# A change to a kernel

A Trainium2 kernel in Tile for eight cores. Each change is traced through the code before it is run; then its result is given, and at the end why.

## The inputs

From the reference program:

~~~python
D_MODEL = 1024
BATCH = 1
SEQ = 1024
DEPTH = 1
CHUNK = 64
CONV_DIM = 512
CONV_WIDTH = 31
SB_HEADS = 8
SB_HEAD_DIM = 64
SB_DIM = SB_HEADS * SB_HEAD_DIM
Q_BLOCK = 128
N_BRANCH = 2
PEER_HEADS = 8
PEER_KEY_DIM = 256
PEER_HALF = PEER_KEY_DIM // 2
N_KEYS = 128
N_EXPERTS = N_KEYS * N_KEYS
PEER_TOPK = 16
TOKEN_BLOCK = 128
LN_EPS = 1e-5
DEEPNORM_ALPHA = (2.0 * DEPTH) ** 0.25
DEEPNORM_BETA = (8.0 * DEPTH) ** -0.25
COL_CONV = 0
COL_Q = COL_CONV + 2 * CONV_DIM
COL_K = COL_Q + SB_DIM
COL_V = COL_K + SB_DIM
COL_GATE = COL_V + SB_DIM
IN_COLS = COL_GATE + N_BRANCH * D_MODEL
kernel_name = "hybrid_conv_stickbreak_peer_deepnorm"
_drawn_inputs = setup_float32
def setup_float32(seed: int = 0) -> dict:
    key = jax.random.key(0)
    ks = jax.random.split(key, 24)
    L, D = DEPTH, D_MODEL
    f32 = jnp.float32
    nrm = lambda k, shape, s: jax.random.normal(k, shape, f32) * s
    x = jax.random.normal(ks[0], (BATCH, SEQ, D), f32)
    w_in = nrm(ks[1], (L, D, IN_COLS), D ** -0.5)
    col_scale = jnp.ones((IN_COLS,), f32).at[COL_V:COL_GATE].set(DEEPNORM_BETA)
    w_in = w_in * col_scale
    b_in = nrm(ks[2], (L, IN_COLS), 0.02)
    conv_w_dw = nrm(ks[3], (L, CONV_WIDTH, CONV_DIM), CONV_WIDTH ** -0.5)
    conv_b_dw = nrm(ks[4], (L, CONV_DIM), 0.02)
    conv_ln_g = 1.0 + nrm(ks[5], (L, CONV_DIM), 0.02)
    conv_ln_b = nrm(ks[6], (L, CONV_DIM), 0.02)
    conv_w_pw2 = nrm(ks[7], (L, CONV_DIM, D), DEEPNORM_BETA * CONV_DIM ** -0.5)
    conv_b_pw2 = nrm(ks[8], (L, D), 0.02)
    sb_w_o = nrm(ks[9], (L, SB_DIM, D), DEEPNORM_BETA * SB_DIM ** -0.5)
    w_out = nrm(ks[10], (L, D, D), DEEPNORM_BETA * D ** -0.5)
    b_out = nrm(ks[11], (L, D), 0.02)
    ln1_g = 1.0 + nrm(ks[12], (L, D), 0.02)
    ln1_b = nrm(ks[13], (L, D), 0.02)
    peer_w_q = nrm(ks[14], (L, D, PEER_HEADS * PEER_KEY_DIM), D ** -0.5)
    peer_keys_1 = nrm(ks[15], (L, PEER_HEADS, N_KEYS, PEER_HALF), PEER_HALF ** -0.5)
    peer_keys_2 = nrm(ks[16], (L, PEER_HEADS, N_KEYS, PEER_HALF), PEER_HALF ** -0.5)
    peer_u = nrm(ks[17], (L, N_EXPERTS, D), D ** -0.5)
    peer_v = nrm(ks[18], (L, N_EXPERTS, D), DEEPNORM_BETA)
    ln2_g = 1.0 + nrm(ks[19], (L, D), 0.02)
    ln2_b = nrm(ks[20], (L, D), 0.02)
    return {"x": x, "w_in": w_in, "b_in": b_in,
            "conv_w_dw": conv_w_dw, "conv_b_dw": conv_b_dw,
            "conv_ln_g": conv_ln_g, "conv_ln_b": conv_ln_b,
            "conv_w_pw2": conv_w_pw2, "conv_b_pw2": conv_b_pw2,
            "sb_w_o": sb_w_o, "w_out": w_out, "b_out": b_out,
            "ln1_g": ln1_g, "ln1_b": ln1_b,
            "peer_w_q": peer_w_q, "peer_keys_1": peer_keys_1, "peer_keys_2": peer_keys_2,
            "peer_u": peer_u, "peer_v": peer_v,
            "ln2_g": ln2_g, "ln2_b": ln2_b}
def setup_float32(seed=0):
    import zlib
    import numpy as np
    out = dict(_drawn_inputs(seed))
    spreads = {}
    factors = {'b_in': 3.204,
     'conv_b_dw': 3.484,
     'conv_ln_g': 4.199,
     'conv_ln_b': 4.323,
     'conv_b_pw2': 2.834,
     'ln2_g': 2.836,
     'ln2_b': 2.949}
    for name, (base, spread) in spreads.items():
        noise = np.random.default_rng([zlib.crc32(name.encode()), seed]).standard_normal(out[name].shape)
        drawn = base * np.exp(spread * noise) if base else spread * noise
        out[name] = __import__('jax').numpy.asarray(drawn.astype(out[name].dtype))
    for name, factor in factors.items():
        out[name] = (out[name] * factor).astype(out[name].dtype)
    return out
def setup_inputs():
    return {k: jnp.asarray(v).astype(jnp.bfloat16) for k, v in setup_float32(0).items()}
~~~

## The kernel

This version passes the check below. Parts that the changes do not touch are left out, as marked.

~~~python
import concourse.bass as bass
from concourse import mybir
from concourse.masks import make_identity
from concourse.kernels.custom_comms.mesh import (
    tile_mesh_allgather_device,
    tile_mesh_alltoall_device,
)
BF = mybir.dt.bfloat16
F32 = mybir.dt.float32
I32 = mybir.dt.int32
ALU = mybir.AluOpType
AF = mybir.ActivationFunctionType
GROUPS = [list(range(8))]
ALPHA = 2.0 ** 0.25
EPS = 1e-5
KB = 1024
CORES = ("core_a", "core_b", "hbm")
def input_shard_spec():
    return {
        "conv_w_dw": (None, None, CORES),
        "conv_b_dw": (None, CORES),
        "peer_u": (None, CORES, None),
        "peer_v": (None, CORES, None),
    }
def kernel(tc, ins, outs):
# ... lines 26 to 30 left out
    arena = tc.alloc_tile_pool(name="arena", bufs=1)
    cst = tc.alloc_tile_pool(name="cst", bufs=1)
    pp = tc.alloc_tile_pool(name="pp", bufs=1, space=bass.MemoryType.PSUM)
    def at(shape, dt, off, name):
        return arena.tile(shape, dt, name=name, offset=off)
    def ps_g(name="pg"):
        return pp.tile([128, 512], F32, name=name, tag="g", bufs=2)
    def ps_o(name="po"):
        return pp.tile([128, 512], F32, name=name, tag="o", bufs=2)
    def ps_z(name="pz"):
        return pp.tile([128, 512], F32, name=name, tag="z", bufs=2)
    def ps_a(name):
        return pp.tile([128, 512], F32, name=name, tag="a", bufs=1)
    def ps_t(shape, name="pt", tag="t"):
        return pp.tile(shape, BF, name=name, tag=tag, bufs={"t": 1, "a": 1, "o": 2, "g": 2}[tag])
    class Region:
        def __init__(self, base, limit):
            self.off, self.limit, self.map = base, limit, {}
        def tile(self, shape, dt, name, bufs=1):
            if name not in self.map:
                n = mybir.dt.size(dt)
                for d in shape[1:]:
                    n *= d
                n = (n + 31) // 32 * 32
                self.map[name] = self.off
                self.off += n * bufs
                assert self.off <= self.limit, (name, self.off / KB)
            return arena.tile(shape, dt, name=name, tag=name, offset=self.map[name], bufs=bufs)
    RA = Region(120 * KB, 157 * KB)
    RT = Region(136 * KB, 157 * KB)
    RR = Region(136 * KB, 157 * KB)
    RP = Region(157 * KB, 165 * KB)
    RB = Region(165 * KB, 190 * KB)
    RS = Region(96 * KB, 120 * KB)
    UT = at([128, 8, 2048], BF, 0, "UT")
    for nm, n in (("fA1", 2048), ("fB1", 2048), ("fD1", 2048), ("h11", 2048)):
        RB.map[nm] = RB.off
        RB.off += n
    wgc = at([128, 8, 256], BF, RB.map["fA1"], "wgc")
    gsend = [at([128, 8, 2, 64], BF, RB.map[nm], f"gsend{c}") for c, nm in enumerate(("fD1", "h11"))]
    xsb = at([128, 8, 1024], BF, 32 * KB, "xsb")
    xT = at([128, 8, 1024], BF, 48 * KB, "xT")
    wout = at([128, 8, 1024], BF, 64 * KB, "wout")
    wpo = [at([128, 4, 1024], BF, (80 + 8 * b) * KB, f"wpo{b}") for b in range(2)]
    wc = RA.tile([128, 8, 320], BF, name="wc")
    xr = x.rearrange("(n p) d -> p n d", p=128)
    wr = w_in.rearrange("(k p) c -> p k c", p=128)
    for n in range(2):
        nc.sync.dma_start(out=xsb[:, n, :], in_=xr[:, n, :])
    for s in (2, 3):
        nc.sync.dma_start(out=wc[:, :, 64 * s:64 * s + 64], in_=wr[:, :, bass.ds(pid * 64 + 512 * s, 64)])
    for n in range(2, 4):
# ... lines 83 to 86 left out
    rows = cst.tile([65, 2048], BF, name="rows")
    nc.vector.memset(rows[:], 0.0)
    for dup in range(2):
        nc.gpsimd.dma_start(out=rows[64:65, 320 + 64 * dup:384 + 64 * dup], in_=ins["conv_b_dw"][:, :])
    nc.gpsimd.dma_start(out=rows[64:65, 448:704], in_=ins["b_in"][:, bass.ds(pid * 256 + 2560, 256)])
    nc.gpsimd.dma_start(out=rows[32:33, 0:1024], in_=ins["conv_b_pw2"][:, :])
    RE = Region(148 * KB + 512, 157 * KB)
    borow = RE.tile([1, 1024], BF, name="borow")
    nc.gpsimd.dma_start(out=borow[:], in_=ins["b_out"][:, :])
    e0 = cst.tile([65, 128], BF, name="e0")
    e1 = cst.tile([65, 64], BF, name="e1")
    e12 = cst.tile([65, 64], BF, name="e12")
    e2 = cst.tile([65, 512], BF, name="e2")
# ... lines 100 to 103 left out
    vecs = cst.tile([64, 128], BF, name="vecs")
    nc.vector.memset(vecs[:], 0.0)
    nc.sync.dma_start(out=rows[64:65, 0:320].rearrange("o (s c) -> o s c", s=5), in_=ins["b_in"][:, 0:2560].rearrange("o (s c) -> o s c", s=5)[:, :, bass.ds(pid * 64, 64)])
    nc.sync.dma_start(out=vecs[0:8, :], in_=ins["ln1_g"][0].rearrange("(k p) -> k p", p=128))
    nc.sync.dma_start(out=vecs[8:16, :], in_=ins["ln1_b"][0].rearrange("(k p) -> k p", p=128))
    nc.sync.dma_start(out=vecs[16:24, 0:64], in_=ins["conv_ln_g"][0].rearrange("(k p) -> k p", p=64))
    nc.sync.dma_start(out=vecs[24:32, 0:64], in_=ins["conv_ln_b"][0].rearrange("(k p) -> k p", p=64))
    nc.sync.dma_start(out=vecs[32:63, 0:64], in_=ins["conv_w_dw"][0])
    for n in range(4, 8):
        nc.sync.dma_start(out=xsb[:, n, :], in_=xr[:, n, :])
    xo = at([128, 1024], BF, 96 * KB, "xo")
    for c in range(2):
        nc.sync.dma_start(out=xo[64 * c:64 * c + 64, :], in_=x[bass.ds(pid * 64 + 512 * c, 64), :])
    warm = cst.tile([128, 1], F32, name="warm")
    nc.gpsimd.memset(warm[:], 0.0)
    nc.scalar.activation(out=warm[:], in_=warm[:], func=AF.Sigmoid)
    bulk_dmas = []
    def bulk(dst, src):
        d = nc.sync.dma_start(out=dst, in_=src)
        bulk_dmas.append(d)
        if len(bulk_dmas) > 2:
            tc.add_manual_dep(
                d.ins, bulk_dmas[-3].ins.name,
                mybir.DependencyInfo(mybir.DependencyClass.Sync, mybir.DependencyReason.DATA), reason="bulk load pacing")
    def behind(inst, prev):
        tc.add_manual_dep(
            inst.ins, prev.ins.name,
            mybir.DependencyInfo(mybir.DependencyClass.NoSync, mybir.DependencyReason.DATA), reason="issue order")
    def load_proj_w():
        for br, src in ((1, ins["sb_w_o"][0]), (0, ins["conv_w_pw2"][0])):
            sr = src.rearrange("(k p) n -> p k n", p=128)
            for hf in range(2):
                bulk(wpo[br][:, 2 * hf:2 * hf + 2, :], sr[:, 2 * hf:2 * hf + 2, :])
        wor = ins["w_out"][0].rearrange("(k p) n -> p k n", p=128)
        for hf in range(4):
            bulk(wout[:, 2 * hf:2 * hf + 2, :], wor[:, 2 * hf:2 * hf + 2, :])
    def load_wq():
        sr = ins["peer_w_q"][0].rearrange("(k p) c -> p k c", p=128)
        for k in range(8):
            bulk(wq[k][:], sr[:, k])
    ur = ins["peer_u"][0].rearrange("(i p) d -> p i d", p=128)
    ident = cst.tile([128, 128], BF, name="ident")
    make_identity(nc, ident[:])
    maskneg = cst.tile([128, 128], BF, name="maskneg")
    nc.gpsimd.memset(maskneg[:], 0.0)
    nc.gpsimd.affine_select(out=maskneg[:], in_=maskneg[:], pattern=[[-1, 128]], compare_op=ALU.is_gt, fill=-1e30, base=0, channel_multiplier=1)
    iota_i = cst.tile([128, 128], I32, name="iota_i")
    nc.gpsimd.iota(iota_i[:], [[1, 128]], base=0, channel_multiplier=0)
    TCH = 8
    iota_r = cst.tile([128, 128, TCH], BF, name="iota_r")
    nc.gpsimd.iota(iota_r[:], [[1, 128], [0, TCH]], base=0, channel_multiplier=0, allow_small_or_imprecise_dtypes=True)
    ones_c = cst.tile([64, 64], BF, name="ones_c")
    nc.gpsimd.memset(ones_c[:], 1.0 / 512)
    ones_d = cst.tile([128, 128], BF, name="ones_d")
    nc.gpsimd.memset(ones_d[:], 1.0 / 1024)
    sel = cst.tile([128, 4, 64], BF, name="sel")
# ... lines 160 to 170 left out
    vT = cst.tile([128, 64], F32, name="vT")
    vTb = cst.tile([128, 64], BF, name="vTb")
    cgh = cst.tile([64, 16], F32, name="cgh")
    dg = cst.tile([128, 16, 128], BF, name="dg")
    def vectors():
        pt = ps_t([128, 64])
        nc.tensor.transpose(out=pt[:], in_=vecs[:], identity=ident[0:64, 0:64])
        nc.vector.tensor_copy(vT[:], pt[:])
        nc.vector.tensor_copy(vTb[:], pt[:])
        nc.vector.tensor_scalar(out=cgh[:], in0=vT[0:64, 16:32], scalar1=0.5, scalar2=None, op0=ALU.mult)
        idb = ident[0:64, 0:64].unsqueeze(1)
        for pi, po, j0, j1, tap in ((0, 0, 0, 16, 32), (1, 0, 0, 15, 33), (0, 1, 1, 16, 33), (1, 1, 0, 16, 32)):
            n = j1 - j0
            nc.gpsimd.tensor_tensor(
                out=dg[64 * pi:64 * pi + 64, j0:j1, 64 * po:64 * po + 64], in0=idb.to_broadcast([64, n, 64]),
                in1=vTb[0:64, tap:tap + 2 * n - 1:2].unsqueeze(2).to_broadcast([64, n, 64]), op=ALU.mult)
    def xpose8(dst, src_fn, eng, tag="t"):
        p = ps_t([128, 8, 128], tag=tag)
        for k in range(8):
            nc.tensor.transpose(out=p[:, k, :], in_=src_fn(k), identity=ident[:])
        if eng == "v":
            nc.vector.tensor_copy(dst, p[:])
        else:
            nc.scalar.copy(dst, p[:])
    qT = RA.tile([64, 1024], BF, name="qT")
    kT = RA.tile([64, 1024], BF, name="kT")
    vS = RA.tile([128, 8, 64], BF, name="vS")
    nc.gpsimd.memset(dg[64:128, 15, 0:64], 0.0)
    nc.gpsimd.memset(dg[0:64, 0, 64:128], 0.0)
    hT2 = RA.tile([128, 1056], BF, name="hT2")
    nc.gpsimd.memset(hT2[:, 0:30], 0.0)
    nc.gpsimd.memset(hT2[:, 1052:1056], 0.0)
    comb = [RP.tile([128, 512], BF, name=f"comb{c}") for c in range(2)]
    P = [RA.tile([128, 1032], F32, f"P{i}") for i in range(2)]
    for i in range(2):
        nc.gpsimd.memset(P[i][:, 0:1], 1.0)
    def px(n, eng, tag):
        xpose8(xT[:, :, 128 * n:128 * n + 128], lambda k: xsb[:, n, 128 * k:128 * k + 128], eng, tag)
    def proj_qk(c):
        cs = slice(512 * c, 512 * c + 512)
        pq = ps_g("pqk")
        for k in range(8):
            nc.tensor.matmul(pq[:], lhsT=wc[:, k, 128:256], rhs=xT[:, k, cs], start=(k == 0), stop=False)
        nc.tensor.matmul(pq[:], lhsT=rows[:, 128:256], rhs=e2[:], start=False, stop=True)
        nc.vector.tensor_scalar(out=qT[:, cs], in0=pq[0:64, :], scalar1=0.125, scalar2=None, op0=ALU.mult)
        nc.scalar.copy(kT[:, cs], pq[64:128, :])
    def proj_v(c):
        pv = ps_g("pv")
        for b in range(4):
            o = pv[:, 64 * b:64 * b + 64]
            for k in range(8):
                nc.tensor.matmul(o, lhsT=xT[:, k, 512 * c + 128 * b:512 * c + 128 * b + 128], rhs=wc[:, k, 256:320], start=(k == 0), stop=False)
            nc.tensor.matmul(o, lhsT=e2[:, 0:128], rhs=rows[:, 256:320], start=False, stop=True)
        nc.vector.tensor_copy(vS[:, 4 * c:4 * c + 4, :], pv[:, 0:256].rearrange("p (b d) -> p b d", b=4))
    def proj_glu(c):
        cs = slice(512 * c, 512 * c + 512)
        pa = ps_g("pag")
        for k in range(8):
            nc.tensor.matmul(pa[:], lhsT=wc[:, k, 0:128], rhs=xT[:, k, cs], start=(k == 0), stop=False)
        nc.tensor.matmul(pa[:], lhsT=rows[:, 0:128], rhs=e2[:], start=False, stop=True)
        sg = RA.tile([128, 512], F32, name="att", bufs=2)[0:64]
        nc.scalar.activation(out=sg[:], in_=pa[64:128, :], func=AF.Sigmoid)
        nc.vector.tensor_tensor(out=hT2[0:64, 30 + 512 * c:542 + 512 * c], in0=pa[0:64, :], in1=sg[:], op=ALU.mult)
        nc.vector.tensor_tensor(out=hT2[64:128, 29 + 512 * c:541 + 512 * c], in0=pa[0:64, :], in1=sg[:], op=ALU.mult)
    cst_ = {}
    def conv(c, j0, j1):
        if j0 == 0:
            cst_[c] = ps_g("pconv")[:, 0:256]
        pc = cst_[c]
        for j in range(j0, j1):
            o = 512 * c + 2 * j
            nc.tensor.matmul(pc, lhsT=dg[:, j, :], rhs=hT2[:, o:o + 511:2], start=(j == 0), stop=False)
        if j1 == 16:
            nc.tensor.matmul(pc, lhsT=rows[:, 320:448], rhs=e2[:, 0:256], start=False, stop=True)
            for par in range(2):
                nc.scalar.copy(comb[c][0:64, par:512:2], pc[64 * par:64 * par + 64, :])
    ast = {}
    sst = {}
    def Z(qb):
        n = 128 * (qb + 1)
        a_rev = RA.tile([128, 1024], F32, "a_rev", bufs=2)
        lq = qT[:, 128 * qb:128 * qb + 128]
        for s in range(0, n, 512):
            w = min(512, n - s)
            last = s + w == n
            z = ps_z("z")
            nc.tensor.matmul(z[:, 0:w], lhsT=lq, rhs=kT[:, s:s + w], start=True, stop=not last)
            if last:
                nc.tensor.matmul(z[:, w - 128:w], lhsT=ident[:], rhs=maskneg[:], start=False, stop=True)
            nc.scalar.activation(out=a_rev[:, n - s - w:n - s][:, ::-1], in_=z[:, 0:w], func=AF.Sigmoid, scale=-1.0)
        ast[qb] = a_rev
    def S(qb):
        n, a_rev = 128 * (qb + 1), ast[qb]
        Pt = P[qb % 2]
        sst[qb] = nc.vector.tensor_tensor_scan(out=Pt[:, 1:n + 1], data0=a_rev[:, 0:n], data1=a_rev[:, 0:n], initial=1.0, op0=ALU.mult, op1=ALU.bypass)
        att = RA.tile([128, 1024], BF, name="att", bufs=2)
        nc.vector.tensor_tensor(out=att[:, 0:n][:, ::-1], in0=Pt[:, 0:n], in1=Pt[:, 1:n + 1], op=ALU.subtract)
        ast[qb] = att
    def T(qb):
        att = ast[qb]
        pt = ps_t([128, 8, 128], "patt", "a")
        for b in range(qb + 1):
            nc.tensor.transpose(out=pt[:, b, :], in_=att[:, 128 * b:128 * b + 128], identity=ident[:])
        attT = RA.tile([128, 8, 128], BF, name="attT", bufs=2)
        nc.scalar.copy(attT[:, 0:qb + 1, :], pt[:, 0:qb + 1, :])
        ast[qb] = attT
    def O(qb):
        c, qo, attT = qb // 4, 128 * (qb % 4), ast[qb]
        po = pp.tile([128, 512], F32, name="po", tag="a", bufs=1)
        for b in range(qb + 1):
            nc.tensor.matmul(po[64:128, 0:128], lhsT=vS[:, b, :], rhs=attT[:, b, :], start=(b == 0), stop=(b == qb))
        nc.scalar.copy(comb[c][64:128, qo:qo + 128], po[64:128, 0:128])
    recv = [RP.tile([128, 8, 64], BF, name=f"recv{c}") for c in range(2)]
    def a2a1(c):
        tile_mesh_alltoall_device(tc, recv[c][:], comb[c][:].rearrange("p (s t) -> p s t", s=8), replica_groups=GROUPS)
    xTo = RB.tile([128, 8, 128], BF, name="xTo")
    gT = [RB.tile([128, 8, 2, 64], BF, name=f"gT{c}") for c in range(2)]
    def own_x():
        xpose8(xTo[:], lambda k: xo[:, 128 * k:128 * k + 128], "a", "o")
    def gates(c, mm):
        pg = ps_g("pgate")
        for k in range(8):
            nc.tensor.matmul(pg[:], lhsT=wgc[:, k, 128 * mm:128 * mm + 128], rhs=xT[:, k, 512 * c:512 * c + 512], start=(k == 0), stop=False)
        nc.tensor.matmul(pg[:], lhsT=rows[:, 448 + 128 * mm:576 + 128 * mm], rhs=e2[:], start=False, stop=True)
        nc.scalar.activation(out=gsend[c][:, :, mm, :], in_=pg[:].rearrange("p (s t) -> p s t", s=8), func=AF.Sigmoid)
    def a2a_gates(c):
        tile_mesh_alltoall_device(
            tc, gT[c][:].rearrange("p r m t -> p r (m t)"), gsend[c][:].rearrange("p s m t -> p s (m t)"), replica_groups=GROUPS)
    keysT = cst.tile([128, 16, 128], BF, name="keysT")
    kst = []
    def load_keys():
        kraw = at([128, 8, 2, 128], BF, RB.map["fA1"], "kraw")[:]
        bulk(kraw[:, :, 0, :], ins["peer_keys_1"][0].rearrange("h k d -> k h d"))
        bulk(kraw[:, :, 1, :], ins["peer_keys_2"][0].rearrange("h k d -> k h d"))
        kst.append(kraw)
    def keys(q):
        kraw = kst[0]
        xpose8(keysT[:, 8 * q:8 * q + 8, :], lambda k: kraw[:, 4 * q + k // 2, k % 2, :], "a")
    ust = {}
    def load_u(qs):
        for q in qs:
            t = at([128, 4, 1024], BF, (112, 96, 104, 112)[q] * KB, f"u{q}")[:]
            for hf in range(2):
                bulk(t[:, 2 * hf:2 * hf + 2, :], ur[:, 4 * q + 2 * hf:4 * q + 2 * hf + 2, :])
            ust[q] = t
    def U(i, eng, tag):
        xpose8(UT[:, :, 128 * i:128 * i + 128], lambda k: ust[i // 4][:, i % 4, 128 * k:128 * k + 128], eng, tag)
    rsR = {"c": RB, "1": RB, "2": RR}
    def rsqrt(v, shape, tag, between=()):
        y = rsR[tag].tile(shape, F32, name="rs_y" + tag)
        t = rsR[tag].tile(shape, F32, name="rs_t" + tag)
        between = list(between)
        def fill():
            if between:
                between.pop(0)()
        yi = y[:].bitcast(I32)
        nc.vector.tensor_scalar(out=yi, in0=v.bitcast(I32), scalar1=1, scalar2=None, op0=ALU.arith_shift_right)
        fill()
        nc.vector.tensor_scalar(out=yi, in0=yi, scalar1=-1.0, scalar2=float(0x5F3759DF), op0=ALU.mult, op1=ALU.add)
        fill()
        for _ in range(2):
            nc.vector.scalar_tensor_tensor(out=t[:], in0=y[:], scalar=-0.5, in1=y[:], op0=ALU.mult, op1=ALU.mult)
            fill()
            nc.vector.tensor_tensor(out=t[:], in0=t[:], in1=v, op=ALU.mult)
            fill()
            nc.vector.scalar_tensor_tensor(out=y[:], in0=t[:], scalar=1.5, in1=y[:], op0=ALU.add, op1=ALU.mult)
        return y
    def bc(ap, n):
        return ap.unsqueeze(1).to_broadcast([ap.shape[0], n, ap.shape[1]])
    def bcl(ap, n):
        return ap.unsqueeze(2).to_broadcast([ap.shape[0], ap.shape[1], n])
    x1hi = [RP.tile([128, 8, 64], BF, name=f"x1hi{c}") for c in range(2)]
    x1lo = [RP.tile([128, 8, 64], BF, name=f"x1lo{c}") for c in range(2)]
    zkeep = {}
    bst = {}
    class Half:
        def __init__(self, c):
            self.c = c
            self.cs = slice(64 * c, 64 * c + 64)
        def f(self, x):
            return RB.tile([128, 8, 64], F32, name=f"f{x}{self.c}")
        def h(self):
            return RB.tile([128, 8, 64], BF, name=f"h1{self.c}", bufs=2)
        def mean_c(self):
            hc = recv[self.c][0:64, :, :]
            pm = ps_o("pm")
            for r in range(8):
                nc.tensor.matmul(pm[0:64, 0:64], lhsT=ones_c[:], rhs=hc[:, r, :], start=(r == 0), stop=(r == 7))
            self.zc = self.f("A")[0:64]
            nc.vector.tensor_tensor(out=self.zc[:], in0=hc, in1=bc(pm[0:64, 0:64], 8), op=ALU.subtract)
            self.sq = self.h()[0:64]
            nc.vector.tensor_tensor(out=self.sq[:], in0=self.zc[:], in1=self.zc[:], op=ALU.mult)
        def var_c(self):
            pv = ps_o("pvar")
            for r in range(8):
                nc.tensor.matmul(pv[0:64, 0:64], lhsT=ones_c[:], rhs=self.sq[:, r, :], start=(r == 0), stop=(r == 7))
            var = RB.tile([64, 64], F32, name="varc")
            nc.vector.tensor_scalar(out=var[:], in0=pv[0:64, 0:64], scalar1=EPS, scalar2=None, op0=ALU.add)
            rs = rsqrt(var[:], [64, 64], "c")
            zc = self.zc
            nc.vector.tensor_tensor(out=zc[:], in0=zc[:], in1=bc(rs[:], 8), op=ALU.mult)
            nc.vector.tensor_tensor(out=zc[:], in0=zc[:], in1=bcl(cgh[:, 0:8], 64), op=ALU.mult)
            nc.vector.tensor_tensor(out=zc[:], in0=zc[:], in1=bcl(cgh[:, 8:16], 64), op=ALU.add)
        def silu(self):
            zc = self.zc
            th = self.f("B")[0:64]
            nc.scalar.activation(out=th[:], in_=zc[:], func=AF.Tanh)
            self.sc = self.h()[:, 0:4, :]
            for par in range(2):
                nc.vector.scalar_tensor_tensor(
                    out=self.sc[64 * par:64 * par + 64], in0=th[:, par:8:2, :], scalar=1.0, in1=zc[:, par:8:2, :], op0=ALU.add, op1=ALU.mult)
        def heads(self):
            self.ao = RB.tile([128, 4, 64], BF, name=f"ao{self.c}")
            for par in range(2):
                nc.scalar.copy(self.ao[64 * par:64 * par + 64], recv[self.c][64:128, par:8:2, :])
        def py(self, br):
            p = ps_o("py")
            src = self.ao if br else self.sc
            for m in range(8):
                o = p[:, 64 * m:64 * m + 64]
                if br == 0:
                    nc.tensor.matmul(o, lhsT=rows[:, 128 * m:128 * m + 128], rhs=e1[:], start=True, stop=False)
                for k in range(4):
                    nc.tensor.matmul(o, lhsT=wpo[br][:, k, 128 * m:128 * m + 128], rhs=src[:, k, :], start=(br == 1 and k == 0), stop=(k == 3))
            self.p = p
        def gated(self, br):
            t = self.f("D" if br else "A")
            nc.vector.scalar_tensor_tensor(
                out=t[:], in0=self.p[:].rearrange("p (m t) -> p m t", m=8), scalar=1.0 / ALPHA,
                in1=gT[self.c][:, 4 * br:4 * br + 4].rearrange("p r m t -> p (r m) t"), op0=ALU.mult, op1=ALU.mult)
            if br:
                self.t2 = t
            else:
                self.pre = self.h()
                nc.vector.tensor_tensor(out=self.pre[:], in0=t[:], in1=self.t2[:], op=ALU.add)
        def residual(self):
            self.pz = ps_o("pzz")
            for m in range(8):
                o = self.pz[:, 64 * m:64 * m + 64]
                nc.tensor.matmul(o, lhsT=ident[:], rhs=xTo[:, m, self.cs], start=(m == 0), stop=False)
                nc.tensor.matmul(o, lhsT=rows[:, 1024 + 128 * m:1152 + 128 * m], rhs=e12[:], start=False, stop=False)
        def mix(self):
            for m in range(8):
                o = self.pz[:, 64 * m:64 * m + 64]
                for k in range(8):
                    nc.tensor.matmul(o, lhsT=wout[:, k, 128 * m:128 * m + 128], rhs=self.pre[:, k, :], start=False, stop=(m == 7 and k == 7))
            self.pz3 = self.pz[:].rearrange("p (m t) -> p m t", m=8)
            self.zb = self.h()
            nc.scalar.copy(self.zb[:], self.pz3)
        def mean_1(self):
            pm = ps_o("pm1")
            for m in range(8):
                nc.tensor.matmul(pm[:, 0:64], lhsT=ones_d[:], rhs=self.zb[:, m, :], start=(m == 0), stop=(m == 7))
            mean = RB.tile([128, 64], F32, name="mean1")
            nc.vector.tensor_copy(mean[:], pm[:, 0:64])
            self.z1 = self.f("A")
            nc.vector.tensor_tensor(out=self.z1[:], in0=self.pz3, in1=bc(mean[:], 8), op=ALU.subtract)
            self.sq1 = self.h()
            nc.vector.tensor_tensor(out=self.sq1[:], in0=self.z1[:], in1=self.z1[:], op=ALU.mult)
        def var_1(self):
            z1 = self.z1
            pv = ps_o("pv1")
            for m in range(8):
                nc.tensor.matmul(pv[:, 0:64], lhsT=ones_d[:], rhs=self.sq1[:, m, :], start=(m == 0), stop=(m == 7))
            var = RB.tile([128, 64], F32, name="var1")
            nc.vector.tensor_scalar(out=var[:], in0=pv[:, 0:64], scalar1=EPS / ALPHA ** 2, scalar2=None, op0=ALU.add)
            rs = rsqrt(var[:], [128, 64], "1")
            nc.vector.tensor_tensor(out=z1[:], in0=z1[:], in1=bc(rs[:], 8), op=ALU.mult)
            nc.vector.tensor_tensor(out=z1[:], in0=z1[:], in1=bcl(vT[:, 0:8], 64), op=ALU.mult)
            nc.vector.tensor_tensor(out=x1hi[self.c][:], in0=z1[:], in1=bcl(vT[:, 8:16], 64), op=ALU.add)
            zkeep[self.c] = z1
    def residual_lo(c):
        z1 = zkeep[c]
        lo = nc.vector.tensor_tensor(out=z1[:], in0=z1[:], in1=bcl(vT[:, 8:16], 64), op=ALU.add)
        behind(lo, sst[7])
        nc.vector.tensor_tensor(out=x1lo[c][:], in0=z1[:], in1=x1hi[c][:], op=ALU.subtract)
    x1all = [at([128, 8, 512], BF, (120 + 8 * c) * KB, f"x1all{c}") for c in range(2)]
    def ag_x1(c):
        tile_mesh_allgather_device(tc, x1all[c][:], x1hi[c][:].rearrange("p k t -> p (k t)"), "R p f -> S p R f", replica_groups=GROUPS)
    wq = [at([128, 2048], BF, (32 + 4 * k) * KB, f"wq{k}") for k in range(8)]
    NC_ = 50
    tst = {}
    def topk_q(c):
        qTb = RT.tile([128, 16, 64], BF, name="qTb")
        qTl = RT.tile([128, 16, 64], BF, name="qTl")
        for hf in range(2):
            pq = ps_o("pq")
            for mm in range(8):
                m = 8 * hf + mm
                for k in range(8):
                    nc.tensor.matmul(pq[:, 64 * mm:64 * mm + 64], lhsT=wq[k][:, 128 * m:128 * m + 128], rhs=x1hi[c][:, k, :], start=(k == 0), stop=(k == 7))
            pq3 = pq[:].rearrange("p (m t) -> p m t", m=8)
            nc.scalar.copy(qTb[:, 8 * hf:8 * hf + 8, :], pq3)
            nc.vector.tensor_tensor(out=qTl[:, 8 * hf:8 * hf + 8, :], in0=pq3, in1=qTb[:, 8 * hf:8 * hf + 8, :], op=ALU.subtract)
        tst[c] = qTb, qTl, [None, None]
    def topk_scores(c, s):
        qTb, qTl, v = tst[c]
        ps = ps_a("psc")
        for h in range(8):
            hg, hl = h // 4, h % 4
            nc.tensor.matmul(ps[64 * hg:64 * hg + 64, 128 * hl:128 * hl + 128], lhsT=qTb[:, 2 * h + s, :], rhs=keysT[:, 2 * h + s, :], start=True, stop=False)
            nc.tensor.matmul(ps[64 * hg:64 * hg + 64, 128 * hl:128 * hl + 128], lhsT=qTl[:, 2 * h + s, :], rhs=keysT[:, 2 * h + s, :], start=False, stop=True)
        pk = RT.tile([128, 4, 128], F32, name="pk")
        nc.vector.scalar_tensor_tensor(
            out=pk[:].bitcast(I32), in0=ps[:].bitcast(I32).rearrange("p (h k) -> p h k", h=4), scalar=-128,
            in1=iota_i[:].unsqueeze(1).to_broadcast([128, 4, 128]), op0=ALU.bitwise_and, op1=ALU.bitwise_or)
        vv = RT.tile([128, 4, 16], F32, name=f"vv{s}")
        for hl in range(4):
            tmp = RT.tile([128, 128], F32, name="tmpk", bufs=2)
            nc.vector.max(out=vv[:, hl, 0:8], in_=pk[:, hl, :])
            nc.vector.match_replace(out=tmp[:], in_to_replace=vv[:, hl, 0:8], in_values=pk[:, hl, :], imm_value=-3e38)
            nc.vector.max(out=vv[:, hl, 8:16], in_=tmp[:])
        v[s] = vv
    def topk_rest(c):
        v = tst[c][2]
        ii = RT.tile([128, 2, 4, 16], I32, name="ii")
        fi = RT.tile([128, 2, 4, 16], F32, name="fi")
        for s in range(2):
            nc.vector.tensor_scalar(out=ii[:, s], in0=v[s][:].bitcast(I32), scalar1=127, scalar2=None, op0=ALU.bitwise_and)
            nc.vector.tensor_scalar(out=fi[:, s], in0=ii[:, s], scalar1=float(131072 if s == 0 else 1024), scalar2=None, op0=ALU.mult)
        cs = RT.tile([128, 4, NC_], F32, name="cs")
        ci = RT.tile([128, 4, NC_], F32, name="ci")
        o = 0
        for r in range(9):
            n = 16 // (r + 1) if r < 8 else 8
            for eng, dst, a, b in ((nc.vector, cs, v[0][:], v[1][:]), (nc.vector, ci, fi[:, 0], fi[:, 1])):
                if r < 8:
                    i0, i1 = a[:, :, r:r + 1].to_broadcast([128, 4, n]), b[:, :, 0:n]
                else:
                    i0, i1 = a[:, :, 8:16], b[:, :, 0:1].to_broadcast([128, 4, 8])
                eng.tensor_tensor(out=dst[:, :, o:o + n], in0=i0, in1=i1, op=ALU.add)
            o += n
        assert o == NC_
        def top16(dst, src, low):
            for hl in range(4):
                tmp = RT.tile([128, NC_], F32, name="tmpc", bufs=2)
                nc.vector.max(out=dst[:, hl, 0:8], in_=src[:, hl, :])
                nc.vector.match_replace(out=tmp[:], in_to_replace=dst[:, hl, 0:8], in_values=src[:, hl, :], imm_value=low)
                nc.vector.max(out=dst[:, hl, 8:16], in_=tmp[:])
        m16 = RT.tile([128, 4, 16], F32, name="m16")
        top16(m16, cs, -3e38)
        d = RT.tile([128, 4, NC_], F32, name="dd")
        nc.vector.tensor_tensor(out=d[:], in0=cs[:], in1=m16[:, :, 0:1].to_broadcast([128, 4, NC_]), op=ALU.subtract)
        nc.scalar.activation(out=d[:], in_=d[:], func=AF.Exp)
        nc.vector.tensor_scalar(out=d[:], in0=d[:], scalar1=1023.0, scalar2=8388608.0, op0=ALU.mult, op1=ALU.add)
        nc.vector.scalar_tensor_tensor(out=d[:], in0=d[:], scalar=8388608.0, in1=ci[:], op0=ALU.subtract, op1=ALU.add)
        mk = RT.tile([128, 4, NC_], F32, name="mk")
        nc.vector.tensor_tensor(out=mk[:], in0=cs[:], in1=m16[:, :, 15:16].to_broadcast([128, 4, NC_]), op=ALU.is_ge)
        nc.vector.tensor_tensor(out=d[:], in0=d[:], in1=mk[:], op=ALU.mult)
        k16 = RT.tile([128, 4, 16], F32, name="k16")
        top16(k16, d, -1.0)
        ki = RT.tile([128, 64], I32, name="ki")
        nc.vector.tensor_copy(ki[:], k16[:].rearrange("p h r -> p (h r)"))
        dec = RT.tile([128, 3, 64], I32, name="dec")
        nc.vector.tensor_scalar(out=dec[:, 0], in0=ki[:], scalar1=17, scalar2=None, op0=ALU.arith_shift_right)
        nc.vector.tensor_scalar(out=dec[:, 1], in0=ki[:], scalar1=10, scalar2=127, op0=ALU.arith_shift_right, op1=ALU.bitwise_and)
        nc.vector.tensor_scalar(out=dec[:, 2], in0=ki[:], scalar1=1023, scalar2=None, op0=ALU.bitwise_and)
        sel3 = RT.tile([128, 3, 64], BF, name="sel3")
        nc.vector.tensor_copy(sel3[:, 0:2], dec[:, 0:2])
        gf = RT.tile([128, 4, 16], F32, name="gf")
        nc.vector.tensor_copy(gf[:].rearrange("p h r -> p (h r)"), dec[:, 2])
        gs = RT.tile([128, 4], F32, name="gs")
        nc.vector.reduce_sum(out=gs[:], in_=gf[:], axis=mybir.AxisListType.X)
        nc.vector.reciprocal(out=gs[:], in_=gs[:])
        nc.vector.tensor_tensor(out=sel3[:, 2].rearrange("p (h r) -> p h r", h=4), in0=gf[:], in1=bcl(gs[:], 16), op=ALU.mult)
        pt = ps_t([128, 3, 64], "psel")
        for a in range(3):
            for hg in range(2):
                rws = slice(64 * hg, 64 * hg + 64)
                nc.tensor.transpose(out=pt[rws, a, :], in_=sel3[rws, a, :], identity=ident[rws, rws])
        idxT = RT.tile([128, 3, 64], BF, name="idxT", bufs=2)
        nc.scalar.copy(idxT[:], pt[:])
        return idxT
    def topk(c):
        topk_q(c)
        topk_scores(c, 0)
        topk_scores(c, 1)
        return topk_rest(c)
    GTs = [at([128, 8, 1024], BF, 32 * KB, f"GT{c}") for c in range(2)]
    Gsb = [at([128, 128, 64], BF, 48 * KB, f"Gsb{c}") for c in range(2)]
    RO = Region(112 * KB, 120 * KB)
    def build_g(c, idxT):
        for t0 in range(0, 64, TCH):
            ohs = []
            for a in range(2):
                oh = RO.tile([128, 128, TCH], BF, name=f"oh{a}", bufs=2)
                nc.vector.tensor_tensor(out=oh[:], in0=iota_r[:], in1=bc(idxT[:, a, t0:t0 + TCH], 128), op=ALU.is_equal)
                if a == 0:
                    nc.vector.tensor_tensor(out=oh[:], in0=oh[:], in1=bc(idxT[:, 2, t0:t0 + TCH], 128), op=ALU.mult)
                ohs.append(oh)
            for u in range(0, TCH, 4):
                pg = ps_g("pG")
                for t in range(4):
                    nc.tensor.matmul(pg[:, 128 * t:128 * t + 128], lhsT=ohs[1][:, :, u + t], rhs=ohs[0][:, :, u + t], start=True, stop=True)
                nc.scalar.copy(Gsb[c][:, :, t0 + u:t0 + u + 4].rearrange("p i t -> p t i"), pg[:].rearrange("p (t i) -> p t i", t=4))
    def a2a_g(c):
        tile_mesh_alltoall_device(tc, GTs[c][:], Gsb[c][:].rearrange("p (s i) t -> p s (i t)", s=8), replica_groups=GROUPS)
    act = [[at([128, 8, 512], BF, (b + 8 * h) * KB, f"act{b}{h}") for h in range(2)] for b in (96, 165)]
    def mm1(c, units=range(16)):
        for i in units:
            pa = ps_z("pmm1")
            for k in range(8):
                nc.tensor.matmul(pa[:], lhsT=UT[:, k, 128 * i:128 * i + 128], rhs=x1all[c][:, :, 64 * k:64 * k + 64], start=(k == 0), stop=(k == 7))
            nc.scalar.activation(
                out=act[c][i // 8][:, i % 8, :].rearrange("p (m r t) -> p r m t", m=4, r=8),
                in_=pa[:].rearrange("p (r m t) -> p r m t", r=8, m=4), func=AF.Gelu)
    def ga(c):
        for i in range(16):
            a = act[c][i // 8][:, i % 8, :].rearrange("p (m r t) -> p m r t", m=4, r=8)
            g = GTs[c][:, :, 64 * i:64 * i + 64].rearrange("p r (m t) -> p m r t", m=4)
            (nc.gpsimd if i % 4 == 3 else nc.vector).tensor_tensor(out=a, in0=a, in1=g, op=ALU.mult)
    V = at([128, 16, 1024], BF, 64 * KB, "V")
    def load_v():
        vr = ins["peer_v"][0].rearrange("(i p) d -> p i d", p=128)
        for q in range(4):
            bulk(V[:, 4 * q:4 * q + 4, :], vr[:, 4 * q:4 * q + 4, :])
    redr = {}
    def mm2(c, ms=range(4), hook=None):
        for m in ms:
            red = RR.tile([128, 1024], BF, name="red", bufs=2)
            for hf in range(2):
                po = ps_z("pmm2")
                for i in range(16):
                    lhsT = act[c][i // 8][:, i % 8, 128 * m:128 * m + 128]
                    nc.tensor.matmul(po[:], lhsT=lhsT, rhs=V[:, i, 512 * hf:512 * hf + 512], start=(i == 0), stop=(i == 15))
                if hf == 0:
                    nc.scalar.mul(red[:, 0:512], po[:], 1.0 / ALPHA)
                    if hook is not None:
                        hook()
                else:
                    nc.scalar.mul(red[:, 512:768], po[:, 0:256], 1.0 / ALPHA)
                    nc.vector.tensor_scalar(out=red[:, 768:1024], in0=po[:, 256:512], scalar1=1.0 / ALPHA, scalar2=None, op0=ALU.mult)
            rr = RR.tile([128, 1024], BF, name="rr", bufs=4)
            tile_mesh_alltoall_device(tc, rr[:], red[:], "R (S p) f -> S (R p) f", {"p": 16}, replica_groups=GROUPS)
            redr[c, m] = rr
    g2 = at([64, 1024], BF, 157 * KB, "g2")
    b2 = at([64, 1024], BF, 159 * KB, "b2")
    def load_ln2():
        nc.sync.dma_start(out=g2[:], in_=ins["ln2_g"][0:1, :].to_broadcast([64, 1024]))
        nc.sync.dma_start(out=b2[:], in_=ins["ln2_b"][0:1, :].to_broadcast([64, 1024]))
    class Final:
        def __init__(self, c, m0, m1, base, ps=ps_o):
            self.ps = ps
            self.a = c, m0, m1, base
            self.n, self.t0 = 16 * (m1 - m0), 16 * m0
# ... lines 616 to 624 left out
        def sums(self):
            c, m0, m1, _ = self.a
            n, t0 = self.n, self.t0
            self.st = RR.tile([64, 2, 6], F32, name="st", bufs=2)
            for hf in range(2):
                o = self.f[hf]
                for m in range(m0, m1):
                    nc.tensor.matmul(o[0:n, :], lhsT=sel[:, m, t0:t0 + n], rhs=redr[c, m][:, 512 * hf:512 * hf + 512], start=False, stop=(m == m1 - 1))
                nc.vector.bn_stats(out=self.st[0:n, hf, :], in_=o[0:n, :])
        def norm(self):
            c, m0, m1, base = self.a
            n, t0, st, f = self.n, self.t0, self.st, self.f
            mv = RR.tile([64, 2], F32, name="mv", bufs=2)
            nc.vector.bn_aggr(out=mv[0:n], in_=st[0:n])
            y = RR.tile([64, 1024], F32, name="y")
            yb = RR.tile([64, 1024], BF, name="yb", bufs=2)
            def centre(q):
                cols = slice(256 * q, 256 * q + 256)
                nc.vector.scalar_tensor_tensor(
                    out=y[0:n, cols], in0=f[q // 2][0:n, 256 * (q % 2):256 * (q % 2) + 256], scalar=mv[0:n, 0:1],
                    in1=g2[0:n, cols], op0=ALU.subtract, op1=ALU.mult)
            var = RR.tile([64, 1], F32, name="var2")
            nc.vector.tensor_scalar(out=var[0:n], in0=mv[0:n, 1:2], scalar1=EPS / ALPHA ** 2, scalar2=None, op0=ALU.add)
            rs = rsqrt(var[0:n], [n, 1], "2", [lambda q=q: centre(q) for q in range(4)])
            nc.vector.scalar_tensor_tensor(out=yb[0:n], in0=y[0:n], scalar=rs[:], in1=b2[0:n], op0=ALU.mult, op1=ALU.add)
            self.yb = yb
        def gather(self):
            c, m0, m1, base = self.a
            n, t0, yb = self.n, self.t0, self.yb
            oall = at([n, 8, 1024], BF, base * KB, f"oall{c}{m0}")
            tile_mesh_allgather_device(tc, oall[:], yb[0:n], "R p f -> S p R f", replica_groups=GROUPS)
            q = 8 * 16 // n if n > 16 else 8
            for r in range(0, 8, q):
                dst = out[0, 512 * c:512 * c + 512, :].rearrange("(r t) d -> t r d", t=64)[t0:t0 + n, r:r + q, :]
                nc.sync.dma_start(out=dst, in_=oall[:, r:r + q, :])
    def final(c, m0, m1, base):
        f = Final(c, m0, m1, base)
        f.rows_of_x1()
        f.sums()
        f.norm()
        f.gather()
    boaf = RE.tile([1, 1024], F32, name="boaf")
    boh = RE.tile([1, 1024], BF, name="boh")
    nc.vector.tensor_scalar(out=boaf[:], in0=borow[:], scalar1=1.0 / ALPHA, scalar2=None, op0=ALU.mult)
    nc.vector.tensor_copy(boh[:], boaf[:])
    nc.vector.tensor_copy(rows[32:33, 1024:2048], boh[:])
    nc.vector.tensor_tensor(out=rows[64:65, 1024:2048], in0=boaf[:], in1=boh[:], op=ALU.subtract)
    load_proj_w()
    b0, b1 = Half(0), Half(1)
    ET = mybir.EngineType
    with tc.manual_schedule(engines={ET.PE, ET.Activation, ET.DVE}):
        for n in range(4):
            px(n, "va"[n % 2], "oto"[n % 3])
        proj_qk(0)
        vectors()
        proj_v(0)
        proj_glu(0)
        Z(0)
        S(0)
        Z(1)
        own_x()
        px(4, "v", "t")
        T(0)
        S(1)
        Z(2)
        px(5, "a", "t")
        O(0)
        T(1)
        S(2)
        Z(3)
        px(6, "v", "t")
        O(1)
        conv(0, 0, 8)
        T(2)
        S(3)
        px(7, "a", "o")
        O(2)
        conv(0, 8, 16)
        T(3)
        O(3)
        a2a1(0)
        gates(0, 0)
        gates(0, 1)
        a2a_gates(0)
        b0.mean_c()
        b0.heads()
        proj_qk(1)
        b0.var_c()
        b0.py(1)
        proj_v(1)
        proj_glu(1)
        load_u((0, 1, 2))
        load_wq()
        gates(1, 0)
        b0.silu()
        b0.gated(1)
        Z(4)
        b0.py(0)
        S(4)
        gates(1, 1)
        a2a_gates(1)
        b0.residual()
        b0.gated(0)
        U(0, "a", "t")
        b0.mix()
        Z(5)
        S(5)
        T(4)
        U(1, "a", "t")
        b0.mean_1()
        O(4)
        conv(1, 0, 8)
        U(2, "a", "t")
        b0.var_1()
        ag_x1(0)
        U(3, "a", "g")
        conv(1, 8, 16)
        T(5)
        U(4, "a", "t")
        load_u((3,))
        load_keys()
        Z(6)
        O(5)
        S(6)
        U(5, "a", "g")
        U(6, "a", "t")
        Z(7)
        S(7)
        topk_q(0)
        T(6)
        U(7, "a", "g")
        O(6)
        U(8, "v", "t")
        U(9, "a", "g")
        T(7)
        U(10, "v", "t")
        O(7)
        a2a1(1)
        keys(0)
        keys(1)
        mm1(0, [0])
        topk_scores(0, 0)
        U(11, "a", "g")
        mm1(0, [1])
        U(12, "v", "t")
        mm1(0, [2])
        U(13, "a", "g")
        topk_scores(0, 1)
        mm1(0, [3])
        U(14, "a", "t")
        U(15, "a", "g")
        b1.mean_c()
        b1.heads()
        mm1(0, [4])
        b1.var_c()
        b1.py(1)
        mm1(0, [5, 6])
        b1.silu()
        b1.gated(1)
        mm1(0, [7])
        b1.py(0)
        b1.residual()
        b1.gated(0)
        mm1(0, [8])
        b1.mix()
        mm1(0, [9])
        b1.mean_1()
        mm1(0, [10])
        b1.var_1()
        ag_x1(1)
    topk_idx = [topk_rest(0)]
    build_g(0, topk_idx[0])
    a2a_g(0)
    residual_lo(0)
    topk_idx.append(topk(1))
    residual_lo(1)
    load_v()
    load_ln2()
    mm1(0, range(11, 16))
    build_g(1, topk_idx[1])
    mm1(1)
    ga(0)
    a2a_g(1)
    mm2(0)
    ga(1)
# ... lines 810 to 834 left out
~~~

## The check

Each version is built for the chip and then run in the instruction-level simulator with its race detector on. The run must end, and the outputs must be finite and agree with the reference within bounds. A version can fail by a data race, a semaphore race, a deadlock, NaN or inf, wrong values, a read of memory that it has not written, or a refusal by the build. The simulator fills memory that was never written with NaN and refuses most reads of bytes that still belong to an earlier tile. Tile gives a tile its slot at its first write; tiles of one tag take their slots in the order in which the code first writes them, while other ready work may be reordered; a deadlock over slots is found when the kernel is built.

## Change 1, to the kernel above

~~~diff
--- before.py
+++ after.py
@@ -73,6 +73,8 @@
     wout = at([128, 8, 1024], BF, 64 * KB, "wout")
     wpo = [at([128, 4, 1024], BF, (80 + 8 * b) * KB, f"wpo{b}") for b in range(2)]
     wc = RA.tile([128, 8, 320], BF, name="wc")
+    hT2 = RA.tile([128, 1056], BF, name="hT2")
+    RA.off = 128 * KB
     xr = x.rearrange("(n p) d -> p n d", p=128)
     wr = w_in.rearrange("(k p) c -> p k c", p=128)
     for n in range(2):
@@ -111,7 +113,7 @@
     nc.sync.dma_start(out=vecs[32:63, 0:64], in_=ins["conv_w_dw"][0])
     for n in range(4, 8):
         nc.sync.dma_start(out=xsb[:, n, :], in_=xr[:, n, :])
-    xo = at([128, 1024], BF, 96 * KB, "xo")
+    xo = at([128, 1024], BF, 112 * KB, "xo")
     for c in range(2):
         nc.sync.dma_start(out=xo[64 * c:64 * c + 64, :], in_=x[bass.ds(pid * 64 + 512 * c, 64), :])
     warm = cst.tile([128, 1], F32, name="warm")
@@ -137,9 +139,9 @@
         wor = ins["w_out"][0].rearrange("(k p) n -> p k n", p=128)
         for hf in range(4):
             bulk(wout[:, 2 * hf:2 * hf + 2, :], wor[:, 2 * hf:2 * hf + 2, :])
-    def load_wq():
+    def load_wq(ks):
         sr = ins["peer_w_q"][0].rearrange("(k p) c -> p k c", p=128)
-        for k in range(8):
+        for k in ks:
             bulk(wq[k][:], sr[:, k])
     ur = ins["peer_u"][0].rearrange("(i p) d -> p i d", p=128)
     ident = cst.tile([128, 128], BF, name="ident")
@@ -194,10 +196,9 @@
             nc.scalar.copy(dst, p[:])
     qT = RA.tile([64, 1024], BF, name="qT")
     kT = RA.tile([64, 1024], BF, name="kT")
-    vS = RA.tile([128, 8, 64], BF, name="vS")
+    vS = at([128, 8, 64], BF, 164 * KB, "vS")
     nc.gpsimd.memset(dg[64:128, 15, 0:64], 0.0)
     nc.gpsimd.memset(dg[0:64, 0, 64:128], 0.0)
-    hT2 = RA.tile([128, 1056], BF, name="hT2")
     nc.gpsimd.memset(hT2[:, 0:30], 0.0)
     nc.gpsimd.memset(hT2[:, 1052:1056], 0.0)
     comb = [RP.tile([128, 512], BF, name=f"comb{c}") for c in range(2)]
@@ -212,7 +213,10 @@
         for k in range(8):
             nc.tensor.matmul(pq[:], lhsT=wc[:, k, 128:256], rhs=xT[:, k, cs], start=(k == 0), stop=False)
         nc.tensor.matmul(pq[:], lhsT=rows[:, 128:256], rhs=e2[:], start=False, stop=True)
-        nc.vector.tensor_scalar(out=qT[:, cs], in0=pq[0:64, :], scalar1=0.125, scalar2=None, op0=ALU.mult)
+        if c == 0:
+            nc.vector.tensor_scalar(out=qT[:, cs], in0=pq[0:64, :], scalar1=0.125, scalar2=None, op0=ALU.mult)
+        else:
+            nc.scalar.mul(qT[:, cs], pq[0:64, :], 0.125)
         nc.scalar.copy(kT[:, cs], pq[64:128, :])
     def proj_v(c):
         pv = ps_g("pv")
@@ -221,7 +225,8 @@
             for k in range(8):
                 nc.tensor.matmul(o, lhsT=xT[:, k, 512 * c + 128 * b:512 * c + 128 * b + 128], rhs=wc[:, k, 256:320], start=(k == 0), stop=False)
             nc.tensor.matmul(o, lhsT=e2[:, 0:128], rhs=rows[:, 256:320], start=False, stop=True)
-        nc.vector.tensor_copy(vS[:, 4 * c:4 * c + 4, :], pv[:, 0:256].rearrange("p (b d) -> p b d", b=4))
+        (nc.scalar.copy if c else nc.vector.tensor_copy)(vS[:, 4 * c:4 * c + 4, :], pv[:, 0:256].rearrange("p (b d) -> p b d", b=4))
+    glu = {}
     def proj_glu(c):
         cs = slice(512 * c, 512 * c + 512)
         pa = ps_g("pag")
@@ -230,6 +235,9 @@
         nc.tensor.matmul(pa[:], lhsT=rows[:, 0:128], rhs=e2[:], start=False, stop=True)
         sg = RA.tile([128, 512], F32, name="att", bufs=2)[0:64]
         nc.scalar.activation(out=sg[:], in_=pa[64:128, :], func=AF.Sigmoid)
+        glu[c] = pa, sg
+    def glu_mul(c):
+        pa, sg = glu[c]
         nc.vector.tensor_tensor(out=hT2[0:64, 30 + 512 * c:542 + 512 * c], in0=pa[0:64, :], in1=sg[:], op=ALU.mult)
         nc.vector.tensor_tensor(out=hT2[64:128, 29 + 512 * c:541 + 512 * c], in0=pa[0:64, :], in1=sg[:], op=ALU.mult)
     cst_ = {}
@@ -309,7 +317,7 @@
     ust = {}
     def load_u(qs):
         for q in qs:
-            t = at([128, 4, 1024], BF, (112, 96, 104, 112)[q] * KB, f"u{q}")[:]
+            t = at([128, 4, 1024], BF, (96, 104, 112, 96)[q] * KB, f"u{q}")[:]
             for hf in range(2):
                 bulk(t[:, 2 * hf:2 * hf + 2, :], ur[:, 4 * q + 2 * hf:4 * q + 2 * hf + 2, :])
             ust[q] = t
@@ -565,7 +573,7 @@
                 nc.scalar.copy(Gsb[c][:, :, t0 + u:t0 + u + 4].rearrange("p i t -> p t i"), pg[:].rearrange("p (t i) -> p t i", t=4))
     def a2a_g(c):
         tile_mesh_alltoall_device(tc, GTs[c][:], Gsb[c][:].rearrange("p (s i) t -> p s (i t)", s=8), replica_groups=GROUPS)
-    act = [[at([128, 8, 512], BF, (b + 8 * h) * KB, f"act{b}{h}") for h in range(2)] for b in (96, 165)]
+    act = [[at([128, 8, 512], BF, b * KB, f"act{b}") for b in bs] for bs in ((104, 96), (165, 173))]
     def mm1(c, units=range(16)):
         for i in units:
             pa = ps_z("pmm1")
@@ -663,135 +671,140 @@
         f.sums()
         f.norm()
         f.gather()
-    boaf = RE.tile([1, 1024], F32, name="boaf")
-    boh = RE.tile([1, 1024], BF, name="boh")
-    nc.vector.tensor_scalar(out=boaf[:], in0=borow[:], scalar1=1.0 / ALPHA, scalar2=None, op0=ALU.mult)
-    nc.vector.tensor_copy(boh[:], boaf[:])
-    nc.vector.tensor_copy(rows[32:33, 1024:2048], boh[:])
-    nc.vector.tensor_tensor(out=rows[64:65, 1024:2048], in0=boaf[:], in1=boh[:], op=ALU.subtract)
+    def b_out_rows():
+        boaf = RE.tile([1, 1024], F32, name="boaf")
+        boh = RE.tile([1, 1024], BF, name="boh")
+        nc.vector.tensor_scalar(out=boaf[:], in0=borow[:], scalar1=1.0 / ALPHA, scalar2=None, op0=ALU.mult)
+        nc.vector.tensor_copy(boh[:], boaf[:])
+        nc.vector.tensor_copy(rows[32:33, 1024:2048], boh[:])
+        nc.vector.tensor_tensor(out=rows[64:65, 1024:2048], in0=boaf[:], in1=boh[:], op=ALU.subtract)
     load_proj_w()
     b0, b1 = Half(0), Half(1)
     ET = mybir.EngineType
     with tc.manual_schedule(engines={ET.PE, ET.Activation, ET.DVE}):
         for n in range(4):
             px(n, "va"[n % 2], "oto"[n % 3])
+        b_out_rows()
         proj_qk(0)
         vectors()
         proj_v(0)
-        proj_glu(0)
         Z(0)
         S(0)
         Z(1)
+        S(1)
+        proj_glu(0)
+        glu_mul(0)
+        T(0)
+        px(4, "v", "t")
+        Z(2)
+        S(2)
+        O(0)
         own_x()
-        px(4, "v", "t")
-        T(0)
-        S(1)
-        Z(2)
-        px(5, "a", "t")
-        O(0)
         T(1)
-        S(2)
+        gates(0, 0)
         Z(3)
-        px(6, "v", "t")
+        S(3)
         O(1)
         conv(0, 0, 8)
         T(2)
-        S(3)
-        px(7, "a", "o")
+        px(5, "v", "t")
+        conv(0, 8, 16)
         O(2)
-        conv(0, 8, 16)
         T(3)
+        px(6, "v", "t")
         O(3)
         a2a1(0)
-        gates(0, 0)
+        load_u((0, 1, 2))
         gates(0, 1)
         a2a_gates(0)
+        px(7, "v", "t")
+        load_wq(range(4))
         b0.mean_c()
         b0.heads()
         proj_qk(1)
         b0.var_c()
         b0.py(1)
         proj_v(1)
+        Z(4)
         proj_glu(1)
-        load_u((0, 1, 2))
-        load_wq()
-        gates(1, 0)
         b0.silu()
         b0.gated(1)
-        Z(4)
         b0.py(0)
-        S(4)
-        gates(1, 1)
-        a2a_gates(1)
         b0.residual()
         b0.gated(0)
         U(0, "a", "t")
+        U(1, "a", "g")
         b0.mix()
+        glu_mul(1)
+        S(4)
+        U(2, "a", "t")
+        b0.mean_1()
+        conv(1, 0, 8)
+        T(4)
+        b0.var_1()
+        conv(1, 8, 16)
+        O(4)
         Z(5)
+        ag_x1(0)
+        U(3, "a", "t")
+        load_u((3,))
         S(5)
-        T(4)
-        U(1, "a", "t")
-        b0.mean_1()
-        O(4)
-        conv(1, 0, 8)
-        U(2, "a", "t")
-        b0.var_1()
-        ag_x1(0)
-        U(3, "a", "g")
-        conv(1, 8, 16)
+        gates(1, 0)
         T(5)
-        U(4, "a", "t")
-        load_u((3,))
-        load_keys()
         Z(6)
         O(5)
         S(6)
-        U(5, "a", "g")
-        U(6, "a", "t")
+        gates(1, 1)
+        a2a_gates(1)
+        load_wq(range(4, 8))
+        load_keys()
+        U(4, "a", "t")
         Z(7)
+        T(6)
         S(7)
-        topk_q(0)
-        T(6)
-        U(7, "a", "g")
         O(6)
-        U(8, "v", "t")
-        U(9, "a", "g")
+        U(5, "a", "t")
+        U(6, "a", "g")
+        U(7, "a", "t")
+        mm1(0, [0])
         T(7)
-        U(10, "v", "t")
         O(7)
         a2a1(1)
-        keys(0)
-        keys(1)
-        mm1(0, [0])
-        topk_scores(0, 0)
+        mm1(0, [1])
+        U(8, "a", "t")
+        U(9, "v", "g")
+        mm1(0, [2])
+        topk_q(0)
+        U(10, "v", "t")
         U(11, "a", "g")
-        mm1(0, [1])
-        U(12, "v", "t")
-        mm1(0, [2])
-        U(13, "a", "g")
-        topk_scores(0, 1)
-        mm1(0, [3])
-        U(14, "a", "t")
-        U(15, "a", "g")
         b1.mean_c()
         b1.heads()
-        mm1(0, [4])
+        mm1(0, [3])
         b1.var_c()
         b1.py(1)
-        mm1(0, [5, 6])
+        U(12, "a", "t")
+        mm1(0, [4])
+        U(13, "a", "g")
+        keys(0)
         b1.silu()
         b1.gated(1)
-        mm1(0, [7])
+        mm1(0, [5])
         b1.py(0)
         b1.residual()
         b1.gated(0)
+        keys(1)
+        topk_scores(0, 0)
+        mm1(0, [6])
+        b1.mix()
+        U(14, "a", "t")
+        mm1(0, [7])
+        b1.mean_1()
+        U(15, "a", "g")
         mm1(0, [8])
-        b1.mix()
-        mm1(0, [9])
-        b1.mean_1()
-        mm1(0, [10])
         b1.var_1()
         ag_x1(1)
+        mm1(0, [9])
+        topk_scores(0, 1)
     topk_idx = [topk_rest(0)]
     build_g(0, topk_idx[0])
     a2a_g(0)
@@ -800,7 +813,7 @@
     residual_lo(1)
     load_v()
     load_ln2()
-    mm1(0, range(11, 16))
+    mm1(0, range(10, 16))
     build_g(1, topk_idx[1])
     mm1(1)
     ga(0)
~~~

### Trace

1. Diff, in order.
- `hT2` is allocated right after `wc`, then `RA.off = 128 * KB`; RA offsets shift.
- `xo` goes from 96 KB to 112 KB.
- `load_wq` takes a list.
- `vS` becomes a fixed 1 KB tile at 164 KB.
- For c = 1 the `qT` scaling and the `vS` copy move to ACT.
- `proj_glu` splits: `glu_mul` now reads `pa` (tag g) and `sg` (tag att) later.
- `u0..u3` sit at 96, 104, 112, 96 KB; `act[0]` at 104 and 96.
- The `b_out` arithmetic becomes `b_out_rows()` inside the manual block.
- The schedule is reordered: `S`, `T`, `U`, `gates`, `keys`, `topk_*`, `mm1`; `keys(0)` and `keys(1)` move later than `b1.mean_c()`.
- `mm1(0, range(10, 16))` replaces `range(11, 16)`.

2. RA layout. `wc` is 8·320·2 = 5120 B: 120–125 KB. `hT2` is 2112 B, ending below 128 KB. `qT` 128–130, `kT` 130–132, `P0` 4128 B from 132 KB, `P1` to 140 KB + 64. The first lazy names are then `a_rev` (Z(0), 8192 B, to 148 KB + 64), `att` (4096 B, to 152 KB + 64) and `attT` (to 156 KB + 64). The limit of 157 KB holds by 960 B. `RE` starts at 148.5 KB and now shares bytes with `att` and `attT`; `b_out_rows()` stands on DVE before `S(0)`, so `borow`, `boaf`, `boh` have finished their uses when `att` is first written. Closed.

3. Do `x1all` and `vS` collide? `x1all0` (120–128) covers `wc` and `hT2`; `ag_x1(0)` follows `proj_glu(1)` and `conv(1, 8, 16)`, their last readers. `x1all1` (128–136) covers `qT`, `kT`, `P0`; `ag_x1(1)` follows `Z(7)` and `S(7)`. RP holds eight 1 KB tiles, so `x1lo1` is 164–165 KB, over `vS`; `residual_lo(1)` follows `O(7)`. Closed.

4. `att` has two slots, first written in the order A0, A1, sg0, A2, A3, sg1, A4... Does sg0 hang? It needs A0's slot, freed by `T(0)`, which is later in the code. `T(0)`'s transposes are on PE, behind only the GLU matmuls, and need A0 from DVE's `S(0)`; neither needs sg0. With each engine's order separate, PE goes ahead and ACT then gets the slot. A2 likewise finds sg0's slot after `glu_mul(0)`, or A1's after `T(1)`, which PE reaches without DVE's `S(2)`. sg1 gets A2's slot after `T(2)`, A5 gets sg1's after `glu_mul(1)`. No cycle visible here.

5. PSUM tag g: pag1 is held from `proj_glu(1)` to `glu_mul(1)`. Between them only `U(1, "a", "g")` takes the other slot. `conv(1, 0, 8)` comes after `glu_mul(1)`. Closed. The ACT operations added for c = 1 read PSUM and write SBUF, which the Trainium skill's PSUM page permits for ScalarE.

6. 96–120 KB. `u2` over `xo`: `load_u((0, 1, 2))` follows `own_x()`. `u3` over `u0`: `load_u((3,))` follows `U(3)`. `act[0][0]` at 104 over `u1`: `mm1(0, [0])` follows `U(7)`. `act[0][1]` at 96 over `u3`: units from 8 start after `U(15)`. `wq[0:4]` over `xsb`: after `px(7)`. `wq[4:8]` over `xT`: after `gates(1,1)`. Units 0–9 plus 10–15 make all 16. The bulk pacing follows code order. All closed.

7. `kraw`. `kraw = at([128, 8, 2, 128], BF, RB.map["fA1"], "kraw")[:]` takes 8·2·128·2 = 4096 B: 165–169 KB, exactly `fA1` (165–167) plus `fB1` (167–169). No hunk moves it. `load_keys()` follows `gates(1, 1)`, so `wgc`, the previous owner, is done. Its readers are the eight transposes of `keys(0)` (h = 0..3) and the eight of `keys(1)` (h = 4..7).

Who next writes these bytes? `b1.mean_c()` does `self.zc = self.f("A")[0:64]`; for c = 1 that is `name=f"f{x}{self.c}"` = `fA1`, at the same 165 KB, written by DVE's `tensor_tensor(out=self.zc[:], ...)`. The old schedule had `keys(0)`, `keys(1)` before it. The new one has
`b1.mean_c()`, `b1.heads()`, `mm1(0, [3])`, `b1.var_c()`, `b1.py(1)`, ..., `keys(0)`, `b1.silu()`, `b1.gated(1)`, ..., `b1.gated(0)`, `keys(1)`.
The question is whether `kraw` can be free at that write. A tile's release depends on all its accessors, so `kraw` is released only when `keys(1)`'s last transpose has read it.

8. Following the wait round. DVE stands at `zc`'s first write, waiting for `kraw`'s release. PE order is fixed by `manual_schedule`: mean matmuls of `b1.mean_c()`, `mm1(0, [3])`, then the variance matmuls of `b1.var_c()`, `rhs=self.sq[:, r, :]`. `sq` is DVE's product of `zc`, right behind the blocked write. So PE stops at `var_c`, before `keys(0)` and `keys(1)`. `keys(1)` is further behind `b1.py(0)`, which reads `self.sc` out of `silu`, made from `zc`. Cycle: zc → release of `kraw` → `keys(1)` on PE → variance matmul → sq → zc.

Can any order of ready work escape? The PE order is manual, and `sq` truly needs `zc`. Using only `zc`'s partitions 0–63 does not help: the tile `fA1` is [128, 8, 64] and `kraw` covers all partitions of the same bytes. Waiting longer for the DMA of `kraw` does not help either.

9. Could it be a stale read instead? That would need the builder to hand `fA1` over before `keys` read `kraw`. The release rule of step 7 puts the wait first, so the cycle is met first.

10. Remaining places. `topk_q(0)` follows `S(7)` and `O(7)`, so RT over `P1`, `a_rev`, `att`, `attT` is free. `topk_scores(0, 0)` stands after `keys(1)`, so `keysT` is filled before it is read. `h11` over `gsend1`: `a2a_gates(1)` is earlier. No further fault. The parts partly left out do not alter the cycle.

11. Weighing: the early `sg0` slot use resolves by PE running ahead. The move of `keys` behind `b1.mean_c()` does not: it is a slot cycle on every schedule, to be found at the build as a deadlock. The remaining alternative is a stale read of `kraw`.

Verdict before the run: it deadlocks (chance of passing: 4 in 100).

### Result

The version deadlocked.

~~~text
concourse.bass_interp.DeadlockException: Deadlock detected!
Tile V_267 (needed by I-2364, InstDMACopy from kernel.py::124) is waiting for a slot of tag 'offset=65536 bytes=32768 bufs=1 align_bytes=32' of pool 'arena' (bufs=1); live tiles on the bytes of that tag's free slots: wout_116, wpo0_117, wpo1_118.
Tile b2_269 (needed by I-2369, InstDMACopy from kernel.py::618) is waiting for a slot of tag 'offset=162816 bytes=2048 bufs=1 align_bytes=32' of pool 'arena' (bufs=1); live tiles on the bytes of that tag's free slots: recv1_240.
Tile fA1_1381 (needed by I-1382, InstTensorTensor from kernel.py::368) is waiting for a slot of tag 'fA1' (without tag= or offset=, a tile's tag is its name) of pool 'arena' (bufs=1); live tiles on the bytes of that tag's free slots: kraw_1066.
If tiles on the same bytes must be live at the same time, give one of them other bytes, for example with offset= or a larger ring window.
Core 0, ins I-1384, InstTensorTensor from kernel.py::370 deadlocked waiting for instruction I-1382, InstTensorTensor from kernel.py::368 to complete in instruction I-1384
Core 0, ins I-1399, InstMatmult from kernel.py::374 deadlocked waiting for instruction I-1384, InstTensorTensor from kernel.py::370 to complete in instruction I-1399
Core 0, ins I-1400, InstMatmult from kernel.py::374 deadlocked waiting for instruction I-1384, InstTensorTensor from kernel.py::370 to complete in instruction I-1400
Core 0, ins I-1400, InstMatmult from kernel.py::374 deadlocked waiting for instruction I-1399, InstMatmult from kernel.py::374 to start in instruction I-1400
Core 0, ins I-1401, InstMatmult from kernel.py::374 deadlocked waiting for instruction I-1400, InstMatmult from kernel.py::374 to start in instruction I-1401
Core 0, ins I-1403, InstMatmult from kernel.py::374 deadlocked waiting for 
~~~

## Why change 1 failed

Another version passed the same check. Against the failing version:

~~~diff
--- before.py
+++ after.py
@@ -777,6 +777,8 @@
         topk_q(0)
         U(10, "v", "t")
         U(11, "a", "g")
+        keys(0)
+        keys(1)
         b1.mean_c()
         b1.heads()
         mm1(0, [3])
@@ -785,14 +787,12 @@
         U(12, "a", "t")
         mm1(0, [4])
         U(13, "a", "g")
-        keys(0)
         b1.silu()
         b1.gated(1)
         mm1(0, [5])
         b1.py(0)
         b1.residual()
         b1.gated(0)
-        keys(1)
         topk_scores(0, 0)
         mm1(0, [6])
         b1.mix()
~~~

The message names the pair. `fA1_1381`, needed by an `InstTensorTensor`, waits for a slot whose bytes hold live `kraw_1066`. `load_keys()` places `kraw` at `RB.map["fA1"]` (4096 B), and `b1.mean_c()` writes `self.zc = self.f("A")[0:64]`, the tile `fA1`, on the same first 2048 B.

The change moved `keys(0)` and `keys(1)`, the only readers of `kraw`, behind `b1.mean_c()`. `kraw` is released only after its last transpose, in `keys(1)`. On PE, whose order `manual_schedule` fixes, that comes after `b1.var_c()`'s matmuls, which read `self.sq`. DVE makes `sq` from `zc`, whose first write waits for `kraw`. The cycle closes; the message shows the `sq` instruction waiting for the `zc` one, and matmuls waiting for `sq`.

The waits of `V_267` and `b2_269` name other tiles; they are likely later work held up behind the stopped order.

The deciding rule, that a tile waits for its bytes until the earlier tile's accessors are done, comes from the builder and the message. In the kernel before the change, `keys(0)` and `keys(1)` stood before `b1.mean_c()`. The repair puts them back there and deletes the later calls, which removes the cycle itself.

On a chip. The build stops while the instructions are being ordered, so no program exists and nothing reaches a chip.

The trace in hindsight. Steps 7 and 8 decided it: `kraw` over `fA1`, then the cycle zc, `keys(1)`, variance matmul, sq. Both agree with the message, and their numbers recount: 8·2·128·2 = 4096 B, `fA1` plus `fB1`.

Step 2 says "The limit of 157 KB holds by 960 B". With `att` and `attT` at two slots of 2048 B each, the end is 156 KB + 64, so 960 B is right.



The result settles step 9's doubt: the build stopped on the slot wait, not on a stale read. The other version's pass bears out steps 4 to 6 for its own order, which keeps those hunks; it does not prove each closure separately.

To carry over. When calls are reordered in a manual schedule, for each tile placed on another tile's bytes check that its last access still precedes the other tile's first write, or else that this access does not depend on that write in any way, such as by data, through a slot wait, through the order of first writes in a tag or through a fixed engine order.
